# A change to a kernel

A Trainium2 kernel in Tile for eight cores. Each change is traced through the code before it is run; then its result is given, and at the end why.

## The inputs

From the reference program:

~~~python
D_MODEL = 2048
BATCH = 1
SEQ = 256
DEPTH = 1
CHUNK = 64
D_BRANCH = D_MODEL // 2
HEAD_DIM = 64
RWKV_HEADS = D_BRANCH // HEAD_DIM
ATTN_HEADS = D_BRANCH // HEAD_DIM
LORA_DECAY = 64
LORA_ICLR = 64
DECAY_SCALE = 0.606531
PAST_CHUNKS = 8
PAST = PAST_CHUNKS * CHUNK
BAND = (PAST_CHUNKS + 1) * CHUNK
REL_CLIP = 256
N_BRANCH = 2
NORM_EPS = 1e-6
GN_EPS = 64e-5
IN_SIZES = (D_BRANCH,) * 8 + (D_MODEL,) * 2
D_IN = sum(IN_SIZES)
kernel_name = "hybrid_rwkv7_chunkattn_gated_block"
_first_inputs = setup_float32
_narrow_inputs = setup_float32
~~~

The reference program's inputs, by name, type and shape, before any split over the cores:

~~~text
x: bfloat16 [1, 256, 2048]
pre_norm_g: bfloat16 [1, 2048]
post_norm_g: bfloat16 [1, 2048]
w_in: bfloat16 [1, 2048, 12288]
mu_rkv: bfloat16 [1, 3, 1024]
mu_wa: bfloat16 [1, 2, 2048]
w0: bfloat16 [1, 1024]
w1: bfloat16 [1, 2048, 64]
w2: bfloat16 [1, 64, 1024]
a0: bfloat16 [1, 1024]
a1: bfloat16 [1, 2048, 64]
a2: bfloat16 [1, 64, 1024]
k_k: bfloat16 [1, 1024]
k_a: bfloat16 [1, 1024]
r_k: bfloat16 [1, 16, 64]
ln_x_g: bfloat16 [1, 1024]
ln_x_b: bfloat16 [1, 1024]
rel_bias: bfloat16 [1, 16, 513]
w_branch_rwkv: bfloat16 [1, 1024, 2048]
w_branch_attn: bfloat16 [1, 1024, 2048]
b_merge: bfloat16 [1, 2, 2048]
w_out: bfloat16 [1, 2048, 2048]
~~~

## The kernel

This version passes the check below.

~~~python
from concourse import mybir
import concourse.bass as bass
BF = mybir.dt.bfloat16
F = mybir.dt.float32
A = mybir.AluOpType
AF = mybir.ActivationFunctionType
X = mybir.AxisListType.X
GROUPS = [list(range(8))]
DECAY = 0.606531
def input_shard_spec():
    a = ("core_a", "core_b", "hbm")
    return {
        "mu_rkv": (None, None, a),
        "w0": (None, a), "a0": (None, a), "k_k": (None, a), "k_a": (None, a),
        "ln_x_g": (None, a), "ln_x_b": (None, a),
        "w2": (None, None, a), "a2": (None, None, a),
        "r_k": (None, a, None), "rel_bias": (None, a, None),
        "w_branch_rwkv": (None, None, a), "w_branch_attn": (None, None, a),
        "b_merge": (None, None, a), "w_out": (None, None, a),
        "post_norm_g": (None, a),
    }
def kernel(tc, ins, outs):
    with tc.sbuf_pool(name="sb", bufs=1) as sb, tc.psum_pool(name="ps", bufs=1) as pp:
        with tc.manual_schedule(engines={mybir.EngineType.PE}):
            _body(tc, ins, outs, sb, pp)
def _body(tc, ins, outs, sb, pp):
    nc = tc.nc
    V, S, P, PE = nc.vector, nc.scalar, nc.gpsimd, nc.tensor
    out = outs[0]
    TAGS = {"w_r": "wr", "evr0": "wr", "w_k": "wk", "eva": "wk",
            "w_qa": "wqa", "evo0": "wqa", "w_ka": "wka", "evo1": "wka"}
    def T(shape, dt, name):
        return sb.tile(shape, dt, name=name, tag=TAGS.get(name, name))
    BUFS = {"c": 2, "pj": 2, "at": 1, "sc": 1, "inv": 2}
    def PS(tag, dt=F):
        return pp.tile([128, 512 if dt == F else 1024], dt, name=tag, tag=tag, bufs=BUFS[tag])
    def mm(o, l, r, start=True, stop=True, **k):
        PE.matmul(o, l, r, start=start, stop=stop, **k)
    gm = T([12, 512], BF, "gm")
    nc.scalar.dma_start(out=gm[0:4, :], in_=ins["pre_norm_g"][0].rearrange("(q c) -> q c", q=4))
    nc.scalar.dma_start(out=gm[4:12, :], in_=ins["mu_wa"][0].rearrange("b (q c) -> (b q) c", q=4))
    xv = ins["x"][0].rearrange("(t p) d -> p t d", p=128)
    xq = [T([128, 2, 512], BF, f"x{q}") for q in range(4)]
    w1a1 = T([128, 2, 16, 64], BF, "w1a1")
    def load_x(q):
        nc.sync.dma_start(out=xq[q][:], in_=xv[:, :, 512 * q:512 * q + 512])
    load_x(0)
    for b, n in enumerate(("w1", "a1")):
        nc.sync.dma_start(out=w1a1[:, b].rearrange("p (q i) c -> p q i c", q=4),
                          in_=ins[n][0].rearrange("(q p i) c -> p q i c", q=4, p=128))
    for q in (1, 2, 3):
        load_x(q)
    pid = nc.sync.partition_id()
    rows = T([32, 128], BF, "rows")
    w2a2 = T([128, 128], BF, "w2a2")
    tiny = [(w2a2[0:64, :], ins["w2"][0]), (w2a2[64:128, :], ins["a2"][0]), (rows[0:3, :], ins["mu_rkv"][0])]
    late = []
    for i, n in enumerate(["w0", "a0", "k_k", "k_a", "ln_x_g", "ln_x_b"]):
        (tiny if i < 3 else late).append((rows[3 + i:4 + i, :], ins[n][:, :]))
    late.append((rows[9:10, :], ins["r_k"].rearrange("o h n -> o (h n)")))
    late.append((rows[10:14, :], ins["b_merge"][0].rearrange("b (t p) -> (b t) p", p=128)))
    wv = ins["w_in"][0].rearrange("(q p i) c -> p q i c", q=4, p=128)
    wg = {}
    def load_w(name, j):
        wg[name] = T([128, 16, 128], BF, "w_" + name)
        for q in range(4):
            nc.sync.dma_start(out=wg[name][:, 4 * q:4 * q + 4], in_=wv[:, q, :, bass.ds(pid * 128 + j * 1024, 128)])
            if late and q % 2:
                for _ in range(2 if len(late) > 1 else 1):
                    o, i = late.pop(0)
                    nc.sync.dma_start(out=o, in_=i)
    load_w("k", 1)
    load_w("v", 2)
    load_w("r", 0)
    load_w("qa", 4)
    load_w("ka", 5)
    load_w("zr", 3)
    wb = {}
    def load_m(n, j):
        wg[n] = T([128, 16, 256], BF, "w_" + n)
        for q in range(4):
            nc.sync.dma_start(out=wg[n][:, 4 * q:4 * q + 4], in_=wv[:, q, :, bass.ds(pid * 256 + 8192 + j * 2048, 256)])
    def load_b(n, key):
        wb[n] = T([128, 8, 256], BF, "wb_" + n)
        nc.sync.dma_start(out=wb[n][:], in_=ins[key][0].rearrange("(r p) c -> p r c", p=128))
    bw = T([128, 2, 384], BF, "bw")
    rb = ins["rel_bias"]
    for h in range(2):
        rbv = rb[0, h:h + 1, 1:2]
        nc.sync.dma_start(out=bw[:, h, :], in_=bass.AP(rbv.tensor, rbv.offset, [[1, 128], [1, 384]]))
    load_w("va", 6)
    load_w("za", 7)
    load_m("ma", 1)
    load_b("a", "w_branch_attn")
    load_m("mr", 0)
    load_b("r", "w_branch_rwkv")
    wo = T([128, 16, 256], BF, "wo")
    nc.sync.dma_start(out=wo[:], in_=ins["w_out"][0].rearrange("(k p) c -> p k c", p=128))
    gpb = T([128, 256], BF, "gpb")
    gpv = ins["post_norm_g"]
    nc.sync.dma_start(out=gpb[:], in_=gpv[0:1, :].to_broadcast([128, 256]))
    ones = T([128, 128], BF, "ones")
    ident = T([128, 128], BF, "ident")
    V.memset(ones[:], 1.0)
    P.affine_select(ident[:], ones[:], [[-1, 128]], A.is_equal, 0.0, base=0, channel_multiplier=1)
    I32 = mybir.dt.int32
    ti, si, xi = (T([128, 64], I32, n) for n in ("ti", "si", "xi"))
    P.iota(ti[:], [[1, 64]], base=0, channel_multiplier=0)
    P.iota(si[:], [[0, 64]], base=0, channel_multiplier=1)
    V.tensor_scalar(si[:], si[:], 63, None, A.bitwise_and)
    V.tensor_tensor(xi[:], ti[:], si[:], A.bitwise_xor)
    tf, sf, xf = (T([128, 64], F, n) for n in ("tf", "sf", "xf"))
    for o_, i_ in ((tf, ti), (sf, si), (xf, xi)):
        V.tensor_copy(o_[:], i_[:])
    mskT = T([128, 2, 64], BF, "mskT")
    V.tensor_tensor(mskT[:, 0, :], tf[:], sf[:], A.is_gt)
    V.tensor_tensor(mskT[:, 1, :], tf[:], sf[:], A.is_ge)
    V.tensor_tensor(xf[:], xf[:], mskT[:, 0, :], A.mult)
    for o, i in tiny:
        P.dma_start(out=o, in_=i)
    onesb = T([128, 512], BF, "onesb")
    V.memset(onesb[:], 1.0)
    onesf = T([128, 128], F, "onesf")
    V.memset(onesf[:], 1.0)
    identf = T([128, 128], F, "identf")
    V.tensor_copy(identf[:], ident[:])
    neghalf = T([128, 2], F, "neghalf")
    V.memset(neghalf[:], -0.5)
    bones = T([128, 128], BF, "bones")
    V.memset(bones[:], 0.0)
    V.memset(bones[0:64, 0:64], 1.0)
    V.memset(bones[64:128, 64:128], 1.0)
    hsel = T([128, 2], BF, "hsel")
    V.memset(hsel[:], 0.0)
    V.memset(hsel[0:64, 0:1], 1.0)
    V.memset(hsel[64:128, 1:2], 1.0)
    zeros = T([128, 128], BF, "zeros")
    V.memset(zeros[:], 0.0)
    cmat = T([128, 128], BF, "cmat")
    V.scalar_tensor_tensor(cmat[:], bones[:], -1.0 / 64, ident[:], A.mult, A.add)
    identc2 = T([128, 2, 64], BF, "identc2")
    for i in range(2):
        V.tensor_tensor(identc2[:, i], ident[:, 0:64], ident[:, 64:128], A.add)
    lev = [1, 2, 4, 8, 16, 32]
    lm = {}
    rst = T([128, 4, 65], F, "rst")
    V.memset(rst[:], 1.0)
    V.memset(rst[:, :, 0:1], 0.0)
    hT = T([128, 16, 256], BF, "hT")
    g32 = T([128, 4, 4], F, "g32")
    muwa = T([128, 2, 4, 4], BF, "muwa")
    ssq = T([128, 2, 4], F, "ssq")
    junk = T([128, 512], BF, "junk")
    junka = T([128, 512], BF, "junka")
    wd = T([128, 2, 16, 64], BF, "wd")
    lba = T([128, 257], BF, "lba")
    V.memset(lba[:, 0:1], 0.0)
    E = mybir.EngineType
    warm = T([128, 2], BF, "warm")
    S.activation(warm[:], ones[:, 0:2], AF.Tanh)
    with tc.manual_schedule(engines={E.PE, E.Activation, E.DVE}):
        wps = PS("pj")
        for _ in range(7):
            mm(wps[:, 0:512], ones[:], onesb[:])
        gps = PS("c", BF)
        gpv = gps[:, 0:48].rearrange("p (i n) -> p i n", i=4)
        for i in range(4):
            PE.transpose(gpv[:, i, :], gm[0:12, i::4], ident[0:12, 0:12])
        V.tensor_copy(g32[:], gpv[:, :, 0:4].rearrange("p i q -> p q i"))
        V.tensor_copy(muwa[:], gpv[:, :, 4:12].rearrange("p i (b q) -> p b q i", b=2))
        mu16 = muwa[:].rearrange("p b q i -> p b (q i)")
        def turn(q):
            tps = PS("c", BF), PS("sc" if q % 2 else "at", BF)
            for i in range(4):
                tpv = tps[i // 2][:, 0:512].rearrange("p (k t) -> p k t", k=2)
                for j in range(2):
                    PE.transpose(tpv[:, i % 2, 128 * j:128 * j + 128], xq[q][:, j, i::4], ident[:])
            return [t[:, 0:512].rearrange("p (k t) -> p k t", k=2) for t in tps]
        def turn_s(q, tp):
            for i in range(2):
                S.activation(hT[:, 4 * q + i, :], tp[0][:, i, :], AF.Copy, scale=g32[:, q, i:i + 1])
        def turn_v(q, tp):
            V.tensor_tensor(hT[:, 4 * q + 2:4 * q + 4, :], tp[1], g32[:, q, 2:4].unsqueeze(2).to_broadcast([128, 2, 256]), A.mult)
        def stat(e, q, j):
            xs_ = xq[q][:, j, :]
            if e is S:
                S.activation(junka[:], xs_, AF.Square, accum_out=ssq[:, j, q:q + 1])
            else:
                V.scalar_tensor_tensor(junk[:], xs_, 1.0, xs_, A.mult, A.mult, accum_out=ssq[:, j, q:q + 1])
        lp1, lp0 = PS("inv"), PS("inv")
        def lora(l, w, q):
            for k in range(4 * q, 4 * q + 4):
                for b in range(2):
                    mm(l[64 * b:64 * b + 64, 0:256], w[:, b, k, :], hT[:, k, :], start=(k == 0), stop=(k == 15))
        def warm_up(n):
            for _ in range(n):
                mm(wps[:, 0:512], ones[:], onesb[:])
        t0 = turn(0)
        warm_up(2)
        stat(S, 0, 0)
        turn_s(0, t0)
        V.tensor_tensor(wd[:, 0], w1a1[:, 0], mu16[:, 0].unsqueeze(2).to_broadcast([128, 16, 64]), A.mult)
        P.tensor_tensor(wd[:, 1], w1a1[:, 1], mu16[:, 1].unsqueeze(2).to_broadcast([128, 16, 64]), A.mult)
        turn_v(0, t0)
        t1 = turn(1)
        stat(S, 0, 1)
        turn_s(1, t1)
        turn_v(1, t1)
        stat(V, 1, 0)
        stat(V, 1, 1)
        lora(lp0, w1a1, 0)
        t2 = turn(2)
        turn_s(2, t2)
        turn_v(2, t2)
        lora(lp1, wd, 0)
        t3 = turn(3)
        turn_s(3, t3)
        turn_v(3, t3)
        stat(V, 2, 0)
        stat(S, 2, 1)
        stat(V, 3, 0)
        stat(S, 3, 1)
        lora(lp0, w1a1, 1)
        lora(lp1, wd, 1)
        for q in (2, 3):
            lora(lp0, w1a1, q)
            lora(lp1, wd, q)
        rstd = T([128, 2], F, "rstd")
        V.tensor_reduce(rstd[:], ssq[:], X, A.add)
        V.tensor_scalar(rstd[:], rstd[:], 1.0 / 2048, 1e-6, A.mult, A.add)
        P.tensor_tensor(rstd[:], rstd[:], neghalf[:], A.pow)
        dg = T([128, 2, 128], F, "dg")
        for j in range(2):
            V.tensor_scalar(dg[:, j, :], identf[:], rstd[:, j:j + 1], None, A.mult)
    cb = {}
    for b in lev:
        cb[b] = T([128, 64], BF, f"cb{b}")
        P.tensor_scalar(cb[b][:], xf[:], float(b), None, A.is_ge)
    for b in lev:
        if b == 32:
            lm[b] = cb[b]
        else:
            lm[b] = T([128, 64], BF, f"lm{b}")
            P.tensor_tensor(lm[b][:], cb[b][:], cb[2 * b][:], A.subtract)
    rbc = T([128, 256], F, "rbc")
    def rbc_matmul():
        rps = PS("c")
        mm(rps[:, 0:256], onesf[:], dg[:].rearrange("p a b -> p (a b)"))
        S.activation(rbc[:], rps[:, 0:256], AF.Copy)
    queue = []
    def fill(n):
        while n > 0 and queue:
            try:
                n -= next(queue[0])
            except StopIteration:
                queue.pop(0)
    held = []
    def flush():
        while held:
            held.pop(0)()
    def drain():
        fill(1 << 20)
    def gproj(w, done, hold=False):
        ps = PS("pj")
        for k_ in range(16):
            mm(ps[:, 0:256], w[:, k_, :], hT[:, k_, :], start=(k_ == 0), stop=(k_ == 15))
            if k_ < 15:
                yield 1
        if hold:
            held.append(lambda: done(ps))
        else:
            done(ps)
        yield 1
    raws, shf = {}, {}
    for n in "kvr":
        raws[n] = T([128, 257], F, "raw_" + n)
        V.memset(raws[n][:, 0:1], 0.0)
    def raw(n, ps):
        idx = "rkv".index(n)
        V.tensor_tensor(raws[n][:, 1:257], ps[:, 0:256], rbc[:], A.mult)
        tmp = T([128, 256], F, "tmp_" + n)
        S.activation(tmp[:], raws[n][:, 1:257], AF.Copy, scale=vec2[:, idx:idx + 1])
        return tmp
    def mix(n, tmp):
        idx = "rkv".index(n)
        shf[n] = T([128, 256], BF, "t_" + n)
        V.scalar_tensor_tensor(shf[n][:], raws[n][:, 0:256], MU(idx), tmp[:], A.mult, A.add)
    def shifted(n):
        return gproj(wg[n], lambda ps: mix(n, raw(n, ps)), hold=True)
    pk = PS("pj")
    for k_ in range(8):
        mm(pk[:, 0:256], wg["k"][:, k_, :], hT[:, k_, :], start=(k_ == 0), stop=False)
    vps = PS("sc", BF)
    PE.transpose(vps[:, 0:14], rows[0:14, :], ident[0:14, 0:14])
    vec = T([128, 14], F, "vec")
    V.tensor_copy(vec[:], vps[:, 0:14])
    MU = lambda i: vec[:, i:i + 1]
    KK, KA, LG, LB = vec[:, 5:6], vec[:, 6:7], vec[:, 7:8], vec[:, 8:9]
    vec2 = T([128, 10], F, "vec2")
    V.tensor_scalar(vec2[:, 0:3], vec[:, 0:3], -1.0, 1.0, A.mult, A.add)
    V.tensor_scalar(vec2[:, 3:5], vec[:, 3:5], 0.5, None, A.mult)
    V.tensor_scalar(vec2[:, 5:6], KA, 0.5, None, A.mult)
    V.tensor_scalar(vec2[:, 6:7], KA, -0.5, 1.0, A.mult, A.add)
    bmh = T([128, 4], F, "bmh")
    V.tensor_scalar(bmh[:], vec[:, 10:14], 0.5, None, A.mult)
    rkones = T([128, 128], BF, "rkones")
    V.tensor_scalar(rkones[:], bones[:], vec[:, 9:10], None, A.mult)
    qT, kT = T([128, 256], BF, "qT"), T([128, 256], BF, "kT")
    va = T([128, 2, 128], BF, "va")
    ready = set()
    def need(n):
        while n not in ready:
            fill(1)
    def done_q(ps):
        V.scalar_tensor_tensor(qT[:], ps[:, 0:256], 0.125, rbc[:], A.mult, A.mult)
    def done_k(ps):
        V.tensor_tensor(kT[:], ps[:, 0:256], rbc[:], A.mult)
        ready.add("ka")
    def gva():
        for j in range(2):
            ps = PS("pj")
            for kb in range(16):
                mm(ps[:, 0:128], hT[:, kb, 128 * j:128 * j + 128], wg["va"][:, kb, :], start=(kb == 0), stop=(kb == 15))
                if kb < 15:
                    yield 0.5
            S.activation(va[:, j, :], ps[:, 0:128], AF.Copy, scale=rstd[:, j:j + 1])
            if j:
                ready.add("va")
            yield 0.5
    sil = {}
    def gsilu(n):
        def done(ps):
            zs = T([128, 256], F, "zs_" + n)
            V.tensor_tensor(zs[:], ps[:, 0:256], rbc[:], A.mult)
            th = T([128, 256], F, "th_" + n)
            S.activation(th[:], zs[:], AF.Tanh, scale=0.5)
            sil[n] = T([128, 256], F, "sl_" + n)
            V.scalar_tensor_tensor(sil[n][:], th[:], 1.0, zs[:], A.add, A.mult)
        return gproj(wg[n], done)
    tg = {n: T([128, 2, 256], F, "tg" + n) for n in ("ma", "mr")}
    hg = T([128, 2, 256], F, "hg")
    def ggate(n, j):
        bi, js = (0 if n == "mr" else 1), slice(128 * j, 128 * j + 128)
        ps = PS("pj")
        pv = ps[:, 0:256].rearrange("p (c t) -> p c t", c=2)
        for ct in range(2):
            for k_ in range(16):
                mm(pv[:, ct, :], wg[n][:, k_, 128 * ct:128 * ct + 128], hT[:, k_, js], start=(k_ == 0), stop=(k_ == 15))
                if (ct, k_) != (1, 15):
                    yield 0.5
        g = T([128, 2, 128], F, f"g{n}{j}")
        V.tensor_tensor(g[:], pv, rbc[:, js].unsqueeze(1).to_broadcast([128, 2, 128]), A.mult)
        for ct in range(2):
            S.activation(tg[n][:, ct, js], g[:, ct], AF.Tanh, scale=0.5, bias=bmh[:, 2 * bi + ct:2 * bi + ct + 1])
        if n == "mr":
            V.tensor_scalar(hg[:, :, js], tg[n][:, :, js], 0.5, 0.5, A.mult, A.add)
        yield 0.5
    queue += [shifted("v"), shifted("r"), gproj(wg["qa"], done_q), gproj(wg["ka"], done_k), gsilu("zr"), gva(),
              gsilu("za"), ggate("ma", 0), ggate("mr", 0), ggate("ma", 1), ggate("mr", 1)]
    HF = [slice(0, 64), slice(64, 128)]
    def prod(l, i, tag="c"):
        pvs = []
        for h in range(2):
            ps = PS(tag)
            pv = ps[:, 0:128].rearrange("p (j t) -> p j t", j=2)
            for j in range(2):
                for f in range(2):
                    cs = slice(128 * j + 64 * f, 128 * j + 64 * f + 64)
                    mm(pv[HF[f], j, :], l[HF[h], cs], AR[HF[h], i, cs])
            pvs.append(pv)
        return pvs
    def evac(j, o, i):
        if j:
            S.activation(o, i, AF.Copy)
        else:
            V.tensor_copy(o, i)
    with tc.manual_schedule(engines={E.PE, E.Activation, E.DVE}):
        rbc_matmul()
        for k_ in range(8, 16):
            mm(pk[:, 0:256], wg["k"][:, k_, :], hT[:, k_, :], start=False, stop=(k_ == 15))
        lt = T([128, 256], BF, "lt")
        V.tensor_tensor(lba[:, 1:257], lp1[:, 0:256], rbc[:], A.mult)
        V.tensor_tensor(lt[:], lp0[:, 0:256], rbc[:], A.mult)
        V.tensor_tensor(lt[:], lt[:], lba[:, 0:256], A.add)
        V.tensor_tensor(raws["k"][:, 1:257], pk[:, 0:256], rbc[:], A.mult)
        V.tensor_tensor(lt[:], lt[:], lba[:, 1:257], A.subtract)
        lsb = T([64, 256], BF, "lsb")
        S.activation(lsb[:], lt[0:64, :], AF.Tanh)
        l2 = PS("c"), PS("c")
        fill(13)
        mm(l2[0][:, 0:256], w2a2[0:64, :], lsb[:])
        mm(l2[1][:, 0:256], w2a2[64:128, :], lt[64:128, :])
        tw = T([128, 256], F, "tw")
        ta = T([128, 256], BF, "ta")
        S.activation(tw[:], l2[0][:, 0:256], AF.Tanh, scale=0.5, bias=vec2[:, 3:4])
        tmp_k = T([128, 256], F, "tmp_k")
        S.activation(tmp_k[:], raws["k"][:, 1:257], AF.Copy, scale=vec2[:, 1:2])
        S.activation(ta[:], l2[1][:, 0:256], AF.Tanh, scale=0.5, bias=vec2[:, 4:5])
        kkr, kf, k2, bb = (T([128, 256], BF, n) for n in ("kkr", "kf", "k2", "bb"))
        lw = T([128, 4, 65], F, "lw")
        V.memset(lw[:, :, 0:1], 0.0)
        V.tensor_scalar(lw[:, :, 1:65], tw[:].rearrange("p (c t) -> p c t", t=64), -DECAY / 2, -DECAY / 2, A.mult, A.add)
        L5 = T([128, 4, 65], F, "L5")
        fl = lambda t: t.rearrange("p c t -> p (c t)")
        V.tensor_tensor_scan(fl(L5[:]), fl(rst[:]), fl(lw[:]), 0.0, A.mult, A.add)
        mix("k", tmp_k)
        k = shf["k"]
        V.tensor_scalar(kkr[:], k[:], KK, None, A.mult)
        fill(9)
        c4 = lambda t: t.rearrange("p (c t) -> p c t", t=64)
        eP, eI, eV = (T([128, 256], BF, n) for n in ("eP", "eI", "eV"))
        PC = T([128, 4], F, "PC")
        S.activation(c4(eI[:]), L5[:, :, 1:65], AF.Exp, scale=-1.0)
        S.activation(c4(eV[:]), L5[:, :, 0:64], AF.Exp)
        sq = T([128, 256], BF, "sq")
        S.activation(sq[:], k[:], AF.Square, scale=KK)
        V.scalar_tensor_tensor(bb[:], ta[:], 1.0, kkr[:], A.add, A.mult)
        AR = T([128, 2, 256], BF, "AR")
        bt, kt, be, ke, rk = (T([128, 256], BF, n) for n in ("bt", "kt", "be", "ke", "rk"))
        V.tensor_tensor(AR[:, 0, :], kkr[:], eV[:], A.mult)
        V.tensor_tensor(bt[:], bb[:], eI[:], A.mult)
        fill(7)
        sps = PS("at")
        for j in range(2):
            mm(sps[:, 2 * j:2 * j + 2], sq[:, 128 * j:128 * j + 128], hsel[:])
        nn = T([128, 4], F, "nn")
        V.tensor_scalar(nn[:], sps[:, 0:4], 1e-24, -2.0, A.max, A.mult)
        V.reciprocal(nn[:], nn[:])
        fill(5)
        pvs = prod(bt, 0)
        LabT = T([128, 2, 2, 64], BF, "LabT")
        for j in range(2):
            for h in range(2):
                n1 = nn[:, 2 * j + h:2 * j + h + 1]
                if h:
                    S.activation(LabT[:, j, h, :], pvs[h][:, j, :], AF.Copy, scale=n1)
                else:
                    V.tensor_scalar(LabT[:, j, h, :], pvs[h][:, j, :], n1, None, A.mult)
        LT = {}
        lab4 = LabT[:].rearrange("p j h t -> p (j h) t")
        TT1 = T([128, 2, 2, 64], BF, "TT1")
        for b in lev:
            LT[b] = T([128, 2, 2, 64], BF, f"LT{b}")
        L4 = lambda b: LT[b][:].rearrange("p j h t -> p (j h) t")
        lmb = lambda b: lm[b][:].unsqueeze(1).to_broadcast([128, 4, 64])
        V.tensor_tensor(L4(1), lab4, lmb(1), A.mult)
        V.tensor_tensor(L4(2), lab4, lmb(2), A.mult)
        V.tensor_tensor(TT1[:].rearrange("p j h t -> p j (h t)"), LT[1][:].rearrange("p j h t -> p j (h t)"),
                        identc2[:].rearrange("p h t -> p (h t)").unsqueeze(1).to_broadcast([128, 2, 128]), A.add)
        P.tensor_tensor(L4(4), lab4, lmb(4), A.mult)
        def eye():
            xp = PS("inv"), PS("inv")
            for j in range(2):
                mm(xp[j][:, 0:128], ident[:], identc2[:].rearrange("p h t -> p (h t)"), stop=False)
            return xp
        h2 = lambda t: t.rearrange("p (h t) -> p h t", h=2)
        Tc, TTc = {}, {}
        W = T([128, 2, 2, 128], BF, "W")
        Vn, Kn, Bn = (T([128, 2, 128], BF, n) for n in ("Vn", "Kn", "Bn"))
        xp = eye()
        fill(12)
        for j in range(2):
            for h in range(2):
                for f in range(2):
                    mm(xp[j][HF[f], 64 * h:64 * h + 64], LT[1][HF[f], j, h, :], identc2[HF[f], 0, :], start=False, stop=(h == 1))
            Tc[j] = T([128, 2, 64], BF, f"T1_{j}")
            evac(j, Tc[j][:], h2(xp[j][:, 0:128]))
            TTc[j] = TT1[:, j]
    fill(3)
    S.activation(PC[:], L5[:, :, 64], AF.Exp)
    S.activation(c4(eP[:]), L5[:, :, 1:65], AF.Exp)
    flush()
    V.tensor_scalar(kf[:], ta[:], vec2[:, 5:6], vec2[:, 6:7], A.mult, A.add)
    V.tensor_tensor(k2[:], k[:], kf[:], A.mult)
    V.tensor_tensor(kt[:], k2[:], eI[:], A.mult)
    pcb = PC[:].unsqueeze(2).to_broadcast([128, 4, 64])
    P.tensor_tensor(c4(be[:]), c4(bt[:]), pcb, A.mult)
    P.tensor_tensor(L4(8), lab4, lmb(8), A.mult)
    P.tensor_tensor(c4(ke[:]), c4(kt[:]), pcb, A.mult)
    for b in (16, 32):
        P.tensor_tensor(L4(b), lab4, lmb(b), A.mult)
    dps = {}
    for c in (1, 2):
        dps[c] = T([128, 128], BF, f"dp{c}")
        P.tensor_scalar(dps[c][:], ident[:], PC[:, c:c + 1], None, A.mult)
    LakT, LrbT, LrkT = (T([128, 2, 2, 64], BF, n) for n in ("LakT", "LrbT", "LrkT"))
    ms = lambda i: mskT[:, i, :].unsqueeze(1).to_broadcast([128, 2, 64])
    def side_nat_a():
        v = shf["v"]
        tp = PS("c")
        for j in range(2):
            js = slice(128 * j, 128 * j + 128)
            mm(tp[:, 128 * j:128 * j + 128], v[:, js], cmat[:])
            mm(tp[:, 256 + 128 * j:384 + 128 * j], AR[:, 0, js], ident[:])
        S.activation(Vn[:].rearrange("p j d -> p (j d)"), tp[:, 0:256], AF.Copy)
        S.activation(W[:, :, :, 0:64], tp[:, 256:512].rearrange("p (j h d) -> p j h d", j=2, h=2), AF.Copy)
    def side_nat_b():
        tp = PS("c")
        for j in range(2):
            js = slice(128 * j, 128 * j + 128)
            mm(tp[:, 128 * j:128 * j + 128], ke[:, js], ident[:])
            mm(tp[:, 256 + 128 * j:384 + 128 * j], be[:, js], ident[:])
        S.activation(Kn[:].rearrange("p j d -> p (j d)"), tp[:, 0:256], AF.Copy)
        for j in range(2):
            for h in range(2):
                S.activation(Bn[:, j, HF[h]], tp[:, 256 + 128 * j + 64 * h:320 + 128 * j + 64 * h], AF.Copy, scale=nn[:, 2 * j + h:2 * j + h + 1])
    def side_lak():
        pvs = prod(kt, 0)
        for h in range(2):
            V.tensor_tensor(LakT[:, :, h, :], pvs[h], ms(0), A.mult)
    def side_lv():
        lv = PS("c")
        for j in range(2):
            for h in range(2):
                for f in range(2):
                    mm(lv[HF[f], 128 * j + 64 * h:128 * j + 64 * h + 64], LakT[HF[f], j, h, :], Vn[HF[f], j, HF[h]])
        S.activation(W[:, :, :, 64:128], lv[:, 0:256].rearrange("p (j h d) -> p j h d", j=2, h=2), AF.Copy)
    def side_r():
        while "r" not in shf:
            fill(1)
        flush()
        V.tensor_tensor(AR[:, 1, :], shf["r"][:], eP[:], A.mult)
        P.tensor_tensor(rk[:], shf["r"][:], k2[:], A.mult)
    def side_lrb():
        pvs = prod(bt, 1)
        for j in range(2):
            for h in range(2):
                V.scalar_tensor_tensor(LrbT[:, j, h, :], pvs[h][:, j, :], nn[:, 2 * j + h:2 * j + h + 1], mskT[:, 1, :], A.mult, A.mult)
    def side_lrk():
        pvs = prod(kt, 1)
        for h in range(2):
            V.tensor_tensor(LrkT[:, :, h, :], pvs[h], ms(1), A.mult)
    bv = T([128, 256], F, "bv")
    def side_bonus():
        bps = PS("at")
        mm(bps[:, 0:256], rkones[:], rk[:])
        V.tensor_tensor(bv[:], bps[:, 0:256], shf["v"][:], A.mult)
    gap = {(2, 0): (side_nat_a, 1), (2, 1): (side_r, 4), (4, 0): (side_lak, 1), (4, 1): (None, 4), (8, 0): (side_nat_b, 1), (8, 1): (side_lv, 2),
           (16, 0): (side_lrb, 1), (16, 1): (side_lrk, 2), (32, 0): (side_bonus, 2), (32, 1): (None, 4)}
    def between(b, i):
        f, n = gap.get((b, i), (None, 2))
        if f:
            f()
        fill(n)
    for b in lev[1:]:
        last = b == lev[-1]
        xs = {}
        xp = eye()
        for j in range(2):
            for h in range(2):
                for f in range(2):
                    mm(xp[j][HF[f], 64 * h:64 * h + 64], LT[b][HF[f], j, h, :], Tc[j][HF[f], h, :], start=False, stop=(h == 1))
            xs[j] = T([128, 2, 64], BF, f"X{b}_{j}")
            evac(j, xs[j][:], h2(xp[j][:, 0:128]))
        between(b, 0)
        for j in range(2):
            tps = PS("inv")
            if not last:
                for h in range(2):
                    for f in range(2):
                        mm(tps[HF[f], 64 * h:64 * h + 64], TTc[j][HF[f], h, :], xs[j][HF[f], h, :])
            for h in range(2):
                for f in range(2):
                    mm(tps[HF[f], 128 + 64 * h:192 + 64 * h], xs[j][HF[f], h, :], TTc[j][HF[f], h, :])
            if not last:
                Tc[j] = T([128, 2, 64], BF, f"Tn{b}_{j}")
                evac(j, Tc[j][:], h2(tps[:, 0:128]))
            tt = T([128, 2, 64], BF, f"TTn{b}_{j}")
            evac(j, tt[:], h2(tps[:, 128:256]))
            TTc[j] = tt[:]
        between(b, 1)
    PT = T([128, 2, 2, 256], BF, "PT")
    bias, prb = {}, {}
    for h in range(2):
        for j in range(2):
            n = 128 * (j + 1)
            bt_ = T([128, n], BF, f"bias{h}{j}")
            hi = 255 + 128 * j
            P.tensor_copy(bt_[:], bw[:, h, hi - n + 1:hi + 1][:, ::-1])
            P.memset(bt_[0:64, n - 64:n], -1e30)
            bias[h, j] = bt_
    def score(h, j, tag="at"):
        hs, n = HF[h], 128 * (j + 1)
        sp = PS(tag)
        mm(sp[:, 0:n], ident[:], bias[h, j][:], stop=False)
        mm(sp[:, 0:n], qT[hs, 128 * j:128 * j + 128], kT[hs, 0:n], start=False)
        mx = T([128, 1], F, f"mx{h}{j}")
        V.tensor_reduce(mx[:], sp[:, 0:n], X, A.max, negate=True)
        pr = T([128, n], BF, f"pr{h}{j}")
        rsum = T([128, 1], F, f"rsum{h}{j}")
        S.activation(pr[:], sp[:, 0:n], AF.Exp, bias=mx[:], accum_out=rsum[:])
        V.reciprocal(rsum[:], rsum[:])
        pn = T([128, n], BF, f"pn{h}{j}")
        V.tensor_scalar(pn[:], pr[:], rsum[:], None, A.mult)
        prb[h, j] = pn
    def flip(h, j):
        n = 128 * (j + 1)
        tp = PS("inv", BF)
        for kt_ in range(j + 1):
            PE.transpose(tp[:, 128 * kt_:128 * kt_ + 128], prb[h, j][:, 128 * kt_:128 * kt_ + 128], ident[:])
        evac(j, PT[:, h, 0:j + 1, 128 * j:128 * j + 128], tp[:, 0:n].rearrange("p (k q) -> p k q", q=128))
    need("ka")
    G, H, ZT = {}, {}, {}
    flat = lambda t: t.rearrange("p h d -> p (h d)")
    for j in range(2):
        ps = PS("inv")
        for h in range(2):
            for f in range(2):
                mm(ps[HF[f], 128 * h:128 * h + 128], TTc[j][HF[f], h, :], W[HF[f], j, h, :])
        gh = T([128, 2, 2, 64], BF, f"GH{j}")
        evac(j, gh[:].rearrange("p a h d -> p h a d"), ps[:, 0:256].rearrange("p (h a d) -> p h a d", h=2, a=2))
        G[j], H[j] = gh[:, 0], gh[:, 1]
    MT, St = {}, {}
    sa, sb_ = PS("c"), PS("c")
    sps_ = {0: sa[:, 0:128], 1: sb_[:, 0:128], 2: sa[:, 128:256]}
    def m_t(c):
        j, rs = c // 2, HF[c % 2]
        ps = PS("inv")
        mm(ps[:, 0:128], ident[:], dps[c][:], stop=False)
        mm(ps[:, 0:128], flat(G[j][rs]), Bn[rs, j, :], start=False)
        MT[c] = T([128, 128], BF, f"MT{c}")
        V.tensor_tensor(MT[c][:], ps[:, 0:128], bones[:], A.mult)
    def s_local(c):
        j, rs = c // 2, HF[c % 2]
        o = sps_[c]
        mm(o, Bn[rs, j, :], flat(H[j][rs]), stop=False)
        mm(o, Kn[rs, j, :], Vn[rs, j, :], start=False, stop=(c == 0))
    def s_step(c):
        o = sps_[c]
        if c > 0:
            mm(o, MT[c][:], St[c][:], start=False)
        St[c + 1] = T([128, 128], BF, f"St{c + 1}")
        V.tensor_tensor(St[c + 1][:], o, bones[:], A.mult)
    def z_t(c):
        j, f = c // 2, c % 2
        ZT[c] = T([128, 64], BF, f"ZT{c}")
        zp = PS("inv")
        mm(zp[:, 0:64], ident[:], AR[:, 1, 64 * c:64 * c + 64], stop=False)
        for h in range(2):
            mm(zp[HF[h], 0:64], G[j][HF[f], h, :], LrbT[HF[f], j, h, :], start=False, stop=True)
        S.activation(ZT[c][:], zp[:, 0:64], AF.Copy)
    yps = {}
    def y_local(j):
        yps[j] = PS("sc" if j else "at")[:, 0:128]
        mm(yps[j], zeros[:], ident[:], stop=False)
        for f in range(2):
            for h in range(2):
                o = yps[j][HF[f], HF[h]]
                mm(o, LrkT[HF[f], j, h, :], Vn[HF[f], j, HF[h]], start=False, stop=False)
                mm(o, LrbT[HF[f], j, h, :], H[j][HF[f], h, :], start=False, stop=(j == 0 and f == 0 and h == 1))
    def y_state(c):
        mm(yps[c // 2][HF[c % 2], 0:128], ZT[c][:], St[c][:], start=False)
    yns, evrs, gb = {}, {}, {}
    def norm(j):
        gss = T([128, 2], F, f"gss{j}")
        ysq = T([128, 2, 64], BF, f"ysq{j}")
        for h in range(2):
            S.activation(ysq[:, h, :], yps[j][:, HF[h]], AF.Square, scale=0.125, accum_out=gss[:, h:h + 1])
        V.tensor_scalar(gss[:], gss[:], 64e-5, None, A.add)
        P.tensor_tensor(gss[:], gss[:], neghalf[:], A.pow)
        yns[j] = T([128, 128], BF, f"yn{j}")
        for h in range(2):
            V.tensor_scalar(yns[j][:, HF[h]], yps[j][:, HF[h]], gss[:, h:h + 1], None, A.mult)
    def gates():
        while "zr" not in sil:
            fill(1)
        zr = sil["zr"]
        gs = T([128, 256], F, "gs")
        V.scalar_tensor_tensor(bv[:], bv[:], LB, zr[:], A.add, A.mult)
        V.tensor_scalar(gs[:], zr[:], LG, None, A.mult)
        gb["gs"] = gs
    def y_out(j):
        js = slice(128 * j, 128 * j + 128)
        ytp = PS("inv", BF)
        PE.transpose(ytp[:, 0:128], yns[j][:], ident[:])
        t1 = T([128, 128], F, f"t1{j}")
        V.tensor_tensor(t1[:], ytp[:, 0:128], gb["gs"][:, js], A.mult)
        yr = T([128, 128], BF, f"yr{j}")
        V.tensor_tensor(yr[:], t1[:], bv[:, js], A.add)
        evrs[j] = T([128, 8, 128], BF, f"evr{j}")
        _bcast(tc, evrs[j], yr[:], "R p t -> S p R t", f"r{j}")
    fill(3)
    s_local(0)
    s_step(0)
    m_t(1)
    s_local(1)
    score(0, 0, "sc")
    z_t(1)
    m_t(2)
    s_local(2)
    fill(2)
    s_step(1)
    y_local(0)
    y_state(1)
    norm(0)
    z_t(2)
    z_t(3)
    fill(2)
    s_step(2)
    y_local(1)
    y_state(2)
    fill(3)
    y_state(3)
    norm(1)
    gates()
    fill(2)
    score(0, 1)
    fill(3)
    y_out(0)
    flip(0, 0)
    score(1, 0, "sc")
    fill(5)
    y_out(1)
    flip(0, 1)
    score(1, 1)
    fill(8)
    flip(1, 0)
    fill(6)
    flip(1, 1)
    need("va")
    while "za" not in sil:
        fill(1)
    fill(4)
    za = sil["za"]
    op_ = PS("sc")
    for h in range(2):
        hs = HF[h]
        mm(op_[hs, 0:256], va[:, 0, hs], PT[:, h, 0, :], stop=False)
        mm(op_[hs, 128:256], va[:, 1, hs], PT[:, h, 1, 128:256], start=False)
    ya = T([128, 256], BF, "ya")
    V.scalar_tensor_tensor(ya[:], op_[:, 0:256], 0.5, za[:], A.mult, A.mult)
    eva = T([128, 8, 256], BF, "eva")
    _bcast(tc, eva, ya[:], "R p t -> S p R t", "a")
    ua = T([128, 2, 256], F, "ua")
    evms = {}
    def branch(n, ev, j):
        ps = PS("c")
        pv = ps[:, 0:256].rearrange("p (c t) -> p c t", c=2)
        for ct in range(2):
            for R in range(8):
                mm(pv[:, ct, :], wb[n][:, R, 128 * ct:128 * ct + 128], ev[:, R, :], start=(R == 0), stop=(R == 7))
        return pv
    tail = queue[-2:]
    del queue[-2:]
    for j in range(2):
        js = slice(128 * j, 128 * j + 128)
        drain()
        if j == 0:
            queue += tail
        V.scalar_tensor_tensor(ua[:, :, js], tg["ma"][:, :, js], 1.0, branch("a", eva[:, :, js], j), A.add, A.mult)
        ur = T([128, 2, 128], F, f"ur{j}")
        V.tensor_tensor(ur[:], branch("r", evrs[j], j), hg[:, :, js], A.mult)
        mg = T([128, 2, 128], BF, f"mg{j}")
        V.tensor_tensor(mg[:], ur[:], ua[:, :, js], A.add)
        evms[j] = T([128, 8, 2, 128], BF, f"evm{j}")
        _bcast(tc, evms[j], mg[:], "R p c t -> S p R c t", f"m{j}")
    for j in range(2):
        evm = evms[j]
        wps = PS("c")
        for _ in range(6):
            mm(wps[:, 0:256], ones[:], onesb[:, 0:256])
        om = T([128, 258], BF, f"om{j}")
        ps = PS("sc" if j else "at")
        for q in range(16):
            mm(ps[:, 0:256], evm[:, q // 2, q % 2, :], wo[:, q, :], start=(q == 0), stop=(q == 15))
        jk = T([128, 256], BF, f"jk{j}")
        sc = T([128, 1], F, f"sc{j}")
        S.activation(jk[:], ps[:, 0:256], AF.Square, scale=0.5, accum_out=sc[:])
        V.scalar_tensor_tensor(om[:, 0:256], ps[:, 0:256], 0.5, gpb[:], A.mult, A.mult)
        V.tensor_copy(om[:, 256:257], sc[:])
        V.tensor_tensor(om[:, 257:258], sc[:], om[:, 256:257], A.subtract)
        evo = T([128, 8, 258], BF, f"evo{j}")
        _bcast(tc, evo, om[:], "R p c -> S p R c", f"o{j}")
        tot = T([128, 1], F, f"tot{j}")
        V.tensor_reduce(tot[:], evo[:, :, 256:258], mybir.AxisListType.XY, A.add)
        V.tensor_scalar(tot[:], tot[:], 1.0 / 2048, 1e-6, A.mult, A.add)
        P.tensor_tensor(tot[:], tot[:], neghalf[:, 0:1], A.pow)
        for q in range(4):
            res = T([128, 2, 256], BF, f"res{j}{q}")
            if q % 2 == 0:
                V.tensor_scalar(res[:], evo[:, 2 * q:2 * q + 2, 0:256], tot[:], None, A.mult)
            else:
                S.activation(res[:], evo[:, 2 * q:2 * q + 2, 0:256], AF.Copy, scale=tot[:])
            fr = res[:].rearrange("p r c -> p (r c)")
            V.tensor_tensor(fr, fr, xq[q][:, j, :], A.add)
            (nc.sync if q % 2 == 0 else nc.scalar).dma_start(out=out[0, 128 * j:128 * j + 128, 512 * q:512 * q + 512], in_=fr)
def _bcast(tc, dst, src, pat, stream):
    with tc.collective(replica_groups=GROUPS, shared_outs=[dst[:]], sems=1, stream=stream) as cc:
        (s,) = cc.sems
        inc = cc.remote_dma_broadcast_einops(dst[:], src, remote_sem=s, repeat=pat)
        cc.wait_inc(s, inc, acquire=[dst[:]])
~~~

## The check

Each version is built for the chip and then run in the instruction-level simulator with its race detector on. The run must end, and the outputs must be finite and agree with the reference within bounds. A version can fail by a data race, a semaphore race, a deadlock, NaN or inf, wrong values, a read of memory that it has not written, or a refusal by the build. The simulator fills memory that was never written with NaN and refuses most reads of bytes that still belong to an earlier tile. Tile gives a tile its slot at its first write; tiles of one tag take their slots in the order in which the code first writes them, while other ready work may be reordered; a deadlock over slots is found when the kernel is built.

## Change 1, to the kernel above

~~~diff
--- before.py
+++ after.py
@@ -121,11 +121,14 @@
     onesb = T([128, 512], BF, "onesb")
     V.memset(onesb[:], 1.0)
     onesf = T([128, 128], F, "onesf")
-    V.memset(onesf[:], 1.0)
+    V.memset(onesf[:], 2048 ** 0.5)
     identf = T([128, 128], F, "identf")
     V.tensor_copy(identf[:], ident[:])
     neghalf = T([128, 2], F, "neghalf")
     V.memset(neghalf[:], -0.5)
+    ones16 = T([128, 16], F, "ones16")
+    V.memset(ones16[:], 1.0)
+    junkf = T([128, 16], F, "junkf")
     bones = T([128, 128], BF, "bones")
     V.memset(bones[:], 0.0)
     V.memset(bones[0:64, 0:64], 1.0)
@@ -226,8 +229,8 @@
             lora(lp0, w1a1, q)
             lora(lp1, wd, q)
         rstd = T([128, 2], F, "rstd")
-        V.tensor_reduce(rstd[:], ssq[:], X, A.add)
-        V.tensor_scalar(rstd[:], rstd[:], 1.0 / 2048, 1e-6, A.mult, A.add)
+        for j in range(2):
+            V.scalar_tensor_tensor(junkf[:, 0:4], ssq[:, j, :], 2048e-6 / 4, ones16[:, 0:4], A.add, A.mult, accum_out=rstd[:, j:j + 1])
         P.tensor_tensor(rstd[:], rstd[:], neghalf[:], A.pow)
         dg = T([128, 2, 128], F, "dg")
         for j in range(2):
@@ -419,7 +422,7 @@
         bt, kt, be, ke, rk = (T([128, 256], BF, n) for n in ("bt", "kt", "be", "ke", "rk"))
         V.tensor_tensor(AR[:, 0, :], kkr[:], eV[:], A.mult)
         V.tensor_tensor(bt[:], bb[:], eI[:], A.mult)
-        fill(7)
+        fill(13)
         sps = PS("at")
         for j in range(2):
             mm(sps[:, 2 * j:2 * j + 2], sq[:, 128 * j:128 * j + 128], hsel[:])
@@ -503,7 +506,7 @@
         S.activation(Kn[:].rearrange("p j d -> p (j d)"), tp[:, 0:256], AF.Copy)
         for j in range(2):
             for h in range(2):
-                S.activation(Bn[:, j, HF[h]], tp[:, 256 + 128 * j + 64 * h:320 + 128 * j + 64 * h], AF.Copy, scale=nn[:, 2 * j + h:2 * j + h + 1])
+                V.tensor_scalar(Bn[:, j, HF[h]], tp[:, 256 + 128 * j + 64 * h:320 + 128 * j + 64 * h], nn[:, 2 * j + h:2 * j + h + 1], None, A.mult)
     def side_lak():
         pvs = prod(kt, 0)
         for h in range(2):
@@ -535,8 +538,8 @@
         bps = PS("at")
         mm(bps[:, 0:256], rkones[:], rk[:])
         V.tensor_tensor(bv[:], bps[:, 0:256], shf["v"][:], A.mult)
-    gap = {(2, 0): (side_nat_a, 1), (2, 1): (side_r, 4), (4, 0): (side_lak, 1), (4, 1): (None, 4), (8, 0): (side_nat_b, 1), (8, 1): (side_lv, 2),
-           (16, 0): (side_lrb, 1), (16, 1): (side_lrk, 2), (32, 0): (side_bonus, 2), (32, 1): (None, 4)}
+    gap = {(2, 0): (side_nat_a, 1), (2, 1): (side_r, 4), (4, 0): (side_lak, 1), (4, 1): (None, 4), (8, 0): (side_nat_b, 1), (8, 1): (side_lv, 4),
+           (16, 0): (side_lrb, 1), (16, 1): (side_lrk, 4), (32, 0): (side_bonus, 2), (32, 1): (None, 4)}
     def between(b, i):
         f, n = gap.get((b, i), (None, 2))
         if f:
@@ -708,6 +711,7 @@
     fill(3)
     y_out(0)
     flip(0, 0)
+    fill(8)
     score(1, 0, "sc")
     fill(5)
     y_out(1)
@@ -728,60 +732,75 @@
         mm(op_[hs, 0:256], va[:, 0, hs], PT[:, h, 0, :], stop=False)
         mm(op_[hs, 128:256], va[:, 1, hs], PT[:, h, 1, 128:256], start=False)
     ya = T([128, 256], BF, "ya")
-    V.scalar_tensor_tensor(ya[:], op_[:, 0:256], 0.5, za[:], A.mult, A.mult)
+    V.scalar_tensor_tensor(ya[:], op_[:, 0:256], 0.5 * 2048 ** 0.5, za[:], A.mult, A.mult)
     eva = T([128, 8, 256], BF, "eva")
     _bcast(tc, eva, ya[:], "R p t -> S p R t", "a")
-    ua = T([128, 2, 256], F, "ua")
+    ua = T([128, 2, 2, 128], F, "ua")
     evms = {}
-    def branch(n, ev, j):
-        ps = PS("c")
-        pv = ps[:, 0:256].rearrange("p (c t) -> p c t", c=2)
+    def branch(pv, n, ev, ct):
+        for R in range(8):
+            mm(pv, wb[n][:, R, 128 * ct:128 * ct + 128], ev[:, R, :], start=(R == 0), stop=(R == 7))
+    def branch_a(j):
+        js = slice(128 * j, 128 * j + 128)
+        pa = PS("c")
+        pv = pa[:, 0:256].rearrange("p (c t) -> p c t", c=2)
         for ct in range(2):
-            for R in range(8):
-                mm(pv[:, ct, :], wb[n][:, R, 128 * ct:128 * ct + 128], ev[:, R, :], start=(R == 0), stop=(R == 7))
-        return pv
+            branch(pv[:, ct, :], "a", eva[:, :, js], ct)
+        V.scalar_tensor_tensor(ua[:, j], tg["ma"][:, :, js], 1.0, pv, A.add, A.mult)
+    def branch_r(j, c0, c1):
+        js = slice(128 * j, 128 * j + 128)
+        pr_ = PS("at" if c0 else "sc")
+        pv = pr_[:, 0:256].rearrange("p (c t) -> p c t", c=2)
+        for ct in range(c0, c1):
+            branch(pv[:, ct, :], "r", evrs[j], ct)
+        ur = T([128, c1 - c0, 128], F, f"ur{j}{c0}")
+        V.tensor_tensor(ur[:], pv[:, c0:c1, :], hg[:, c0:c1, js], A.mult)
+        mg = T([128, c1 - c0, 128], BF, f"mg{j}{c0}")
+        V.tensor_tensor(mg[:], ur[:], ua[:, j, c0:c1], A.add)
+        evm = T([128, 8, c1 - c0, 128], BF, f"evm{j}{c0}")
+        _bcast(tc, evm, mg[:], "R p c t -> S p R c t", f"m{j}{c0}")
+        for ct in range(c0, c1):
+            evms[j, ct] = evm[:, :, ct - c0, :]
     tail = queue[-2:]
     del queue[-2:]
+    drain()
+    queue += tail
+    branch_a(0)
+    branch_r(0, 0, 2)
+    drain()
+    branch_a(1)
+    branch_r(1, 0, 1)
+    branch_r(1, 1, 2)
+    wov = wo[:].rearrange("p (r c) n -> p c r n", c=2)
     for j in range(2):
-        js = slice(128 * j, 128 * j + 128)
-        drain()
-        if j == 0:
-            queue += tail
-        V.scalar_tensor_tensor(ua[:, :, js], tg["ma"][:, :, js], 1.0, branch("a", eva[:, :, js], j), A.add, A.mult)
-        ur = T([128, 2, 128], F, f"ur{j}")
-        V.tensor_tensor(ur[:], branch("r", evrs[j], j), hg[:, :, js], A.mult)
-        mg = T([128, 2, 128], BF, f"mg{j}")
-        V.tensor_tensor(mg[:], ur[:], ua[:, :, js], A.add)
-        evms[j] = T([128, 8, 2, 128], BF, f"evm{j}")
-        _bcast(tc, evms[j], mg[:], "R p c t -> S p R c t", f"m{j}")
-    for j in range(2):
-        evm = evms[j]
-        wps = PS("c")
-        for _ in range(6):
-            mm(wps[:, 0:256], ones[:], onesb[:, 0:256])
-        om = T([128, 258], BF, f"om{j}")
-        ps = PS("sc" if j else "at")
-        for q in range(16):
-            mm(ps[:, 0:256], evm[:, q // 2, q % 2, :], wo[:, q, :], start=(q == 0), stop=(q == 15))
-        jk = T([128, 256], BF, f"jk{j}")
-        sc = T([128, 1], F, f"sc{j}")
-        S.activation(jk[:], ps[:, 0:256], AF.Square, scale=0.5, accum_out=sc[:])
-        V.scalar_tensor_tensor(om[:, 0:256], ps[:, 0:256], 0.5, gpb[:], A.mult, A.mult)
-        V.tensor_copy(om[:, 256:257], sc[:])
-        V.tensor_tensor(om[:, 257:258], sc[:], om[:, 256:257], A.subtract)
-        evo = T([128, 8, 258], BF, f"evo{j}")
-        _bcast(tc, evo, om[:], "R p c -> S p R c", f"o{j}")
+        om = T([128, 2, 130], mybir.dt.uint16, f"om{j}")
+        pss = PS("inv"), PS("inv")
+        for ct in range(2):
+            if j:
+                wps = PS("c")
+                for _ in range(3):
+                    mm(wps[:, 0:256], ones[:], onesb[:, 0:256])
+            for ab in range(2):
+                for R in range(8):
+                    mm(pss[ab][:, 0:128], evms[j, ct][:, R, :], wov[:, ct, R, 128 * ab:128 * ab + 128],
+                       start=(ct == 0 and R == 0), stop=(ct == 1 and R == 7))
+        evo = T([128, 8, 2, 130], mybir.dt.uint16, f"evo{j}")
+        jk = T([128, 2, 128], BF, f"jk{j}")
+        for ab in range(2):
+            S.activation(jk[:, ab], pss[ab][:, 0:128], AF.Square, scale=0.5, accum_out=om[:, ab, 128:130].bitcast(F))
+            V.scalar_tensor_tensor(om[:, ab, 0:128].bitcast(BF), pss[ab][:, 0:128], 0.5 * 2048 ** 0.5, gpb[:, 128 * ab:128 * ab + 128], A.mult, A.mult)
+        _bcast(tc, evo, om[:], "R p a c -> S p R a c", f"o{j}")
         tot = T([128, 1], F, f"tot{j}")
-        V.tensor_reduce(tot[:], evo[:, :, 256:258], mybir.AxisListType.XY, A.add)
-        V.tensor_scalar(tot[:], tot[:], 1.0 / 2048, 1e-6, A.mult, A.add)
+        V.scalar_tensor_tensor(junkf[:].rearrange("p (r a) -> p r a", r=8), evo[:, :, :, 128:130].bitcast(F).rearrange("p r a o -> p r (a o)"),
+                               2048e-6 / 16, ones16[:].rearrange("p (r a) -> p r a", r=8), A.add, A.mult, accum_out=tot[:])
         P.tensor_tensor(tot[:], tot[:], neghalf[:, 0:1], A.pow)
         for q in range(4):
-            res = T([128, 2, 256], BF, f"res{j}{q}")
+            res = T([128, 2, 2, 128], BF, f"res{j}{q}")
             if q % 2 == 0:
-                V.tensor_scalar(res[:], evo[:, 2 * q:2 * q + 2, 0:256], tot[:], None, A.mult)
+                V.tensor_scalar(res[:], evo[:, 2 * q:2 * q + 2, :, 0:128].bitcast(BF), tot[:], None, A.mult)
             else:
-                S.activation(res[:], evo[:, 2 * q:2 * q + 2, 0:256], AF.Copy, scale=tot[:])
-            fr = res[:].rearrange("p r c -> p (r c)")
+                S.activation(res[:], evo[:, 2 * q:2 * q + 2, :, 0:128].bitcast(BF), AF.Copy, scale=tot[:])
+            fr = res[:].rearrange("p r a c -> p (r a c)")
             V.tensor_tensor(fr, fr, xq[q][:, j, :], A.add)
             (nc.sync if q % 2 == 0 else nc.scalar).dma_start(out=out[0, 128 * j:128 * j + 128, 512 * q:512 * q + 512], in_=fr)
 def _bcast(tc, dst, src, pat, stream):
~~~

### Trace

1. The hunks, in order.
- `onesf` is filled with 2048**0.5. New tiles are `ones16` and `junkf`, [128,16] fp32, 64 B per partition each.
- `rstd` comes from two `scalar_tensor_tensor` with `accum_out`; the 1/2048 scaling is gone.
- `fill(7)` becomes `fill(13)` in the second manual block.
- The scaled copies to `Bn` move from ScalarE to VectorE.
- Two gap counts rise from 2 to 4, and a `fill(8)` precedes `score(1, 0, "sc")`.
- `ya` gains sqrt(2048). `ua` is laid out [j, ct, t]. Branches use tags "c", "sc" and "at". `evm` splits into `evm00`, `evm10`, `evm11`.
- The output product goes to two "inv" tiles. `om` and `evo` are uint16 with 130 columns per half, carrying an fp32 sum as two words.

2. The normalisation. Each `V.scalar_tensor_tensor(junkf[:, 0:4], ssq[:, j, :], 2048e-6 / 4, ones16[:, 0:4], A.add, A.mult, accum_out=rstd[:, j:j + 1])` sums four terms (s + 2048e-6/4)·1, giving S + 2048e-6. The power -0.5 gives r/sqrt(2048), where r is the true reciprocal RMS. `ones16` is set to 1.0 before the block, and all of `ssq` is written by `stat` (q 0..3, j 0..1).

3. Does every reader of `rstd` get the missing factor? Reader one is `dg`, then `rbc_matmul` with `onesf`: the factor returns, so `rbc` = r. The only use of `onesf` is that matmul. Reader two is `gva`, `scale=rstd[:, j:j + 1]`, so `va` is small by sqrt(2048). Attention is linear in `va`, and `0.5 * 2048 ** 0.5` in `ya` restores it. No third reader exists.

4. `fill(13)` and the "pj" slots. Each projection costs 16 units. Fills in and just after the block were 13, 9, 7, 5, 12, 3 (sums 13, 22, 29, 34, 46, 49); they are now 13, 22, 35, 40, 52, 55. Projection v takes 1–16, r 17–32, qa 33–48, ka 49–64.

5. Can qa's first matmul (unit 33) starve? "pj" has two slots, and v and r hold them until their `raw` reads, printed only at `flush()` after the block. Unit 33 now sits before the `sps` matmuls; before the change it sat at `fill(5)`, before `prod(bt, 0)`, whose `LabT` evacuation is also DVE work in the manual block. The passing version therefore already needed the `raw("v")` read to be issued ahead of a later manual DVE instruction. That read is outside the block, where DVE is not manual, and depends only on v's matmuls, `rbc` and `raws`. None of these depends on `sps` or `nn`, so the earlier position creates no cycle.

6. Next, unit 48. `done_q` now falls inside `fill(12)`, within the manual block. Its DVE place follows `TT1` and precedes the `Tc` evacuation; it needs qa's matmuls, issued earlier on PE, and `rbc`. ka at unit 49 needs one freed slot: either r's `raw` or qa's `done_q`, neither of which depends on ka or on the later T1 matmuls. `flush()` still finds both held entries, since both completed by unit 32.

7. Count the queue to the tail. After the level loop the sum is 55 + (1+4+1+4+1+4+1+4+2+4) = 81. Then 84, 86, 88, 91, 93, 96, the new 8 gives 104, then 109, 117, 123, and 127 after `fill(4)`. Ends of generators: zr 80, va 96, za 112, ma0 128, mr0 144, ma1 160, mr1 176. At 127 the queue holds ma0 (unfinished), mr0, ma1 and mr1, so `queue[-2:]` is still ma1 and mr1, unstarted. The first `drain()` completes ma0 and mr0; the second the others. `hg` and `tg` are thus written before each branch reads them. `sil["zr"]` exists at `gates()`.

8. `Bn` on VectorE: one PSUM input, an fp32 [P,1] scalar from SBUF, bf16 SBUF output, all legal. `Kn` is read by ScalarE from the same bank of `tp`; Tile orders two engines on one bank within a tensor, so the collision hazard that the Trainium skill's PSUM page describes does not open.

9. Branch slots. `branch_a(0)` takes "c" after `sa` and `sb_` have had their last reads. `branch_r(0,0,2)` takes "sc" after `op_` is read into `ya`; `branch_r(1,0,1)` takes "sc" again after `ur00` is formed; `branch_r(1,1,2)` takes "at", last used by `score(1, 1)`. Each reader depends on `tg["ma"]` or `hg` and its own bank only. Shapes: `ua[:, j]` is [128,2,128], matching `pv` and `tg["ma"][:, :, js]`; for c0=1, c1=2, `pv[:, 1:2]`, `hg[:, 1:2, js]` and `ua[:, 1, 1:2]` agree. That last half writes columns 128–255 and reads only these.

10. Output product. `wov[:, ct, R]` is row block 2R+ct, and `evms[j, ct][:, R]` is rank R's half ct: the same pairing as q//2, q%2. Two accumulations are open at once (ab 0 and 1), but in separate "inv" tiles, so separate banks. The start flag at (ct 0, R 0) therefore clears only its own bank; the last at (1, 7) closes 16 terms. For j=1 both tiles wait on j=0's activation and multiply, which do not depend on j=1.

11. Bit views. Row ab starts at 260·ab bytes; the fp32 word lies at 256 and 516, both multiples of 4, meeting the alignment rule of the Trainium skill's SBUF page. Columns 0:128 and 128:130 for both halves are all written before `_bcast` reads `om`, so no byte is unwritten. In `evo` the fp32 strides are 130 per r and 65 per a, whole numbers. `"p r a o -> p r (a o)"` merges a unit dimension o, which loses no addressing; how the builder groups a unit dimension is not printed.

12. Final values. Sixteen terms sum to S + 2048e-6; `om` carries 0.5·sqrt(2048)·ps·g; the product is 0.5·ps·g/sqrt(S/2048 + 1e-6). Columns 512q + 256r + 128a + c match `fr`. The fp32 sum replaces a bf16 pair, so precision is not lost. `evo` grows from 4128 to 4160 B in tags `wqa` and `wka`, and `evm` bytes are the same in total; growth is under 200 B. One more broadcast stream exists (eight in all); a limit on these is not printed.

13. Weighing. No ordering, slot or scale fault was found. The riskiest access is the fp32 view of the uint16 `evo`, closed by the 130-column pitch and by `om` being fully written before `_bcast`. What remains open is builder treatment of the unit-dimension merge and of the extra stream. The forecast is a pass.

Verdict before the run: it passes the check (chance of passing: 77 in 100).

### Result

The version passed the check.

## Why change 1 passed

A near version produced NaN or inf:

~~~text
concourse.bass_interp.WorkerFailure: Worker process crashed during simulation: 1 (exit code 1), 3 (exit code 1), 6 (exit code 1)
Worker 1 raised bass_rust.NonfiniteError: om0_1488 has 1 nan elements, 0.0030048076923076925%
(The other workers' errors are in this exception's `raised`, and on stderr.)
~~~

From that version to this one:

~~~diff
--- before.py
+++ after.py
@@ -774,5 +774,5 @@
     wov = wo[:].rearrange("p (r c) n -> p c r n", c=2)
     for j in range(2):
-        om = T([128, 2, 130], BF, f"om{j}")
+        om = T([128, 2, 130], mybir.dt.uint16, f"om{j}")
         pss = PS("inv"), PS("inv")
         for ct in range(2):
@@ -785,9 +785,9 @@
                     mm(pss[ab][:, 0:128], evms[j, ct][:, R, :], wov[:, ct, R, 128 * ab:128 * ab + 128],
                        start=(ct == 0 and R == 0), stop=(ct == 1 and R == 7))
-        evo = T([128, 8, 2, 130], BF, f"evo{j}")
+        evo = T([128, 8, 2, 130], mybir.dt.uint16, f"evo{j}")
         jk = T([128, 2, 128], BF, f"jk{j}")
         for ab in range(2):
             S.activation(jk[:, ab], pss[ab][:, 0:128], AF.Square, scale=0.5, accum_out=om[:, ab, 128:130].bitcast(F))
-            V.scalar_tensor_tensor(om[:, ab, 0:128], pss[ab][:, 0:128], 0.5 * 2048 ** 0.5, gpb[:, 128 * ab:128 * ab + 128], A.mult, A.mult)
+            V.scalar_tensor_tensor(om[:, ab, 0:128].bitcast(BF), pss[ab][:, 0:128], 0.5 * 2048 ** 0.5, gpb[:, 128 * ab:128 * ab + 128], A.mult, A.mult)
         _bcast(tc, evo, om[:], "R p a c -> S p R a c", f"o{j}")
         tot = T([128, 1], F, f"tot{j}")
@@ -798,7 +798,7 @@
             res = T([128, 2, 2, 128], BF, f"res{j}{q}")
             if q % 2 == 0:
-                V.tensor_scalar(res[:], evo[:, 2 * q:2 * q + 2, :, 0:128], tot[:], None, A.mult)
+                V.tensor_scalar(res[:], evo[:, 2 * q:2 * q + 2, :, 0:128].bitcast(BF), tot[:], None, A.mult)
             else:
-                S.activation(res[:], evo[:, 2 * q:2 * q + 2, :, 0:128], AF.Copy, scale=tot[:])
+                S.activation(res[:], evo[:, 2 * q:2 * q + 2, :, 0:128].bitcast(BF), AF.Copy, scale=tot[:])
             fr = res[:].rearrange("p r a c -> p (r a c)")
             V.tensor_tensor(fr, fr, xq[q][:, j, :], A.add)
~~~

The likeliest breaking point is the new packing of an fp32 sum into `om`. ScalarE writes it through `om[:, ab, 128:130].bitcast(F)`: two 16-bit words beside 128 bf16 products, and `_bcast` then sends all of `om[:]`. The line that keeps this right is `om = T([128, 2, 130], mybir.dt.uint16, f"om{j}")`, with `evo` declared alike and each product or product read cast with `.bitcast(BF)`.

The near version declared both tiles BF. Its message names `om0_1488` with 1 NaN element and 0.0030048 %, and 128 × 2 × 130 = 33280 elements gives exactly 1/33280. The message does not name the element. The passing run writes the same products and sums and its outputs are finite, so it is the low half of one fp32 sum: the upper half of a finite sum is itself a finite bf16, while the low half is arbitrary mantissa bits and can match a NaN pattern.

The deciding rule, which the message fits, is that the simulator in general tests the operands that an instruction or a DMA reads for finiteness, in the dtype of the view through which each is read; `_bcast` reads `om[:]` with no bitcast, so here that is the tile's declared dtype. Unsigned words have no NaN. The fp32 value itself was sound, and `_bcast` shows no cast, so on a chip the near version's bytes would probably travel unchanged (not run). The passing kernel before the change held `om[:, 256:258]` as two true bf16 values, a head and a remainder, which that test accepts.

The trace in hindsight. The forecast was right, but the trace did not see what the uint16 type is for. Steps 11 and 13 looked at the right packing, an fp32 sum held as two 16-bit words, yet closed it on alignment, the 130-column pitch and full writing; the near version, with the same offsets and the same writes, still failed. The recount agrees elsewhere: unit 33 falls in `fill(13)`, 127 units are spent before the tail is cut, there are sixteen sum terms, 4160 B per `evo`, and eight streams against seven before. The pass settles the two doubts left open, the `(a o)` merge and the extra stream, for the simulator only. Step 5's scheduling order rested on builder behaviour that is not printed, and the pass bears it out.

To carry over. When a change packs fp32 bits into a tile of 16-bit elements, check the dtype of each view through which those bytes are read (the tile's declared dtype where the read takes no bitcast) as well as the alignment: read through a 16-bit float view, half of a finite number can read as NaN to the simulator's finiteness test.
